# A change to a kernel

A Trainium2 kernel in Tile. Each change is traced through the code before it is run; then its result is given, and at the end why.

## The inputs

From the reference program:

~~~python
D_MODEL = 1024
BATCH = 1
SEQ = 256
DEPTH = 4
GRID_W = 64
CTX_LEN = 256
N_MIXERS = 3
N_ATTN_LAYERS = (DEPTH + 2) // N_MIXERS
N_POOL_LAYERS = (DEPTH + 1) // N_MIXERS
N_RET_LAYERS = DEPTH // N_MIXERS
ATTN_HEADS = 16
ATTN_KV_HEADS = 4
ATTN_GROUP = ATTN_HEADS // ATTN_KV_HEADS
HEAD_DIM = D_MODEL // ATTN_HEADS
WINDOW = 128
ATTN_BLOCK = 128
ROPE_BASE = 10000.0
NEG_INF = -1e30
POOL_WINDOWS = (2, 4, 8, 16)
POOL_GROUPS = len(POOL_WINDOWS)
POOL_GROUP_DIM = D_MODEL // POOL_GROUPS
RET_HEADS = 4
RET_DK = D_MODEL // RET_HEADS
RET_DV = 2 * RET_DK
RET_CHUNK = 128
RET_BWD_OFFSET = 0.5
FFN_HIDDEN = ((8 * D_MODEL + 3 * 256 - 1) // (3 * 256)) * 256
NORM_EPS = 1e-6
kernel_name = 'hybrid_interleaved_dit_block'
_drawn_inputs = setup_inputs
def setup_inputs(seed: int = 0) -> dict:
    key = jax.random.key(seed)
    ks = jax.random.split(key, 20)
    def nrm(k, shape, scale):
        return jax.random.normal(k, shape, jnp.float32) * scale
    qkv_cols = (ATTN_HEADS + 2 * ATTN_KV_HEADS) * HEAD_DIM
    ret_cols = 2 * RET_HEADS * RET_DK + 3 * RET_HEADS * RET_DV
    return {
        'x': nrm(ks[0], (BATCH, SEQ, D_MODEL), 1.0),
        'c': nrm(ks[1], (BATCH, D_MODEL), 1.0),
        'ctx': nrm(ks[2], (BATCH, CTX_LEN, D_MODEL), 1.0),
        'c_ctx': nrm(ks[3], (D_MODEL,), 1.0),
        'ada_w': nrm(ks[4], (DEPTH, D_MODEL, 6 * D_MODEL), 0.5 * D_MODEL ** -0.5),
        'ada_b': nrm(ks[5], (DEPTH, 6 * D_MODEL), 0.02),
        'norm_mix': 1.0 + nrm(ks[6], (DEPTH, D_MODEL), 0.1),
        'norm_ffn': 1.0 + nrm(ks[7], (DEPTH, D_MODEL), 0.1),
        'attn_w_qkv': nrm(ks[8], (N_ATTN_LAYERS, D_MODEL, qkv_cols), D_MODEL ** -0.5),
        'attn_w_o': nrm(ks[9], (N_ATTN_LAYERS, ATTN_HEADS * HEAD_DIM, D_MODEL), (ATTN_HEADS * HEAD_DIM) ** -0.5),
        'attn_q_norm': 1.0 + nrm(ks[10], (N_ATTN_LAYERS, HEAD_DIM), 0.1),
        'attn_k_norm': 1.0 + nrm(ks[11], (N_ATTN_LAYERS, HEAD_DIM), 0.1),
        'attn_sink': nrm(ks[12], (N_ATTN_LAYERS, ATTN_HEADS), 1.0),
        'pool_w': nrm(ks[13], (N_POOL_LAYERS, POOL_GROUPS, POOL_GROUP_DIM, POOL_GROUP_DIM), POOL_GROUP_DIM ** -0.5),
        'pool_scale': 1.0 + nrm(ks[14], (N_POOL_LAYERS, D_MODEL), 0.1),
        'ret_w_in': nrm(ks[15], (N_RET_LAYERS, D_MODEL, ret_cols), D_MODEL ** -0.5),
        'ret_w_o': nrm(ks[16], (N_RET_LAYERS, RET_HEADS * RET_DV, D_MODEL), (RET_HEADS * RET_DV) ** -0.5),
        'ffn_w_gate': nrm(ks[17], (DEPTH, D_MODEL, FFN_HIDDEN), D_MODEL ** -0.5),
        'ffn_w_up': nrm(ks[18], (DEPTH, D_MODEL, FFN_HIDDEN), D_MODEL ** -0.5),
        'ffn_w_down': nrm(ks[19], (DEPTH, FFN_HIDDEN, D_MODEL), FFN_HIDDEN ** -0.5),
    }
def setup_inputs(seed=0):
    import zlib
    import numpy as np
    out = dict(_drawn_inputs(seed))
    spreads = {}
    factors = {'attn_q_norm': 8.0, 'attn_k_norm': 8.0, 'attn_sink': 8.0}
    for name, (base, spread) in spreads.items():
        noise = np.random.default_rng([zlib.crc32(name.encode()), seed]).standard_normal(out[name].shape)
        drawn = base * np.exp(spread * noise) if base else spread * noise
        out[name] = jnp.asarray(drawn.astype(out[name].dtype))
    for name, factor in factors.items():
        out[name] = (out[name] * factor).astype(out[name].dtype)
    return out
~~~

## The kernel

This version passes the check below. Parts that the changes do not touch are left out, as marked.

~~~python
from collections import deque
from contextlib import ExitStack
import numpy as np
import concourse.bass as bass
import concourse.tile as tile
from concourse import mybir
from concourse.masks import make_identity
F32 = mybir.dt.float32
F32R = mybir.dt.float32r
BF16 = mybir.dt.bfloat16
I32 = mybir.dt.int32
AF = mybir.ActivationFunctionType
ALU = mybir.AluOpType
AX = mybir.AxisListType
P = 128
D = 1024
KT = 8
T = 256
NL = 4
HID = 2816
HC = 11
EPS = 1e-6
NT = 386
NS4 = 40
NTAIL = 2
LAT = slice(0, 256)
CTX = slice(256, 512)
STREAM = (LAT, CTX)
ADA_ORDER = (2, 0, 3, 1, 4, 5, 8, 6, 9, 7, 10, 11)
SM_ADAB, SM_NORM, SM_PSC, SM_GAIN, SM_SINK, SM_COS, SM_SIN, SM_C, SM_END = np.cumsum(
    [0, NL * 48, 2 * NL * 8, 8, 2 * 2 * 64, 2 * 16, 128, 128, 16]
).tolist()
def tb_cols(tb):
    return slice(tb * P, (tb + 1) * P)
class Builder:
    def __init__(self, ctx, tc, aps):
        self.tc, self.nc, self.a = tc, tc.nc, aps
        nc = self.nc
        pool = lambda name, **kw: ctx.enter_context(tc.tile_pool(name=name, **kw))
        self.cp = pool("const", bufs=1)
        self.s4p = pool("s4", bufs=1)
        self.scp = pool("sc", bufs=4)
        self.stp = pool("st", bufs=4)
        self.psp = pool("ps", bufs=8, space=bass.MemoryType.PSUM)
        self.s4free = deque(range(NS4))
        self.low = NS4
        self.owner = {}
        self.clock = 0.0
        self.later = []
        self.uid = 0
        self.keys = []
        self.tiles = {}
        self.rawt = {}
        self.ndma = self.nprep = self.ntake = 0
        self.la, self.ra = 3, 2
        self.pend = []
        self.adas = {}
        self.adepth = 4
        self.consts()
    def mark(self, label):
        pass
    def name(self, s):
        self.uid += 1
        return f"{s}_{self.uid}"
    def slot(self, dt=F32, shape=(P, 2, 512)):
        i = self.s4free.popleft()
        self.low = min(self.low, len(self.s4free))
        t = self.s4p.tile(list(shape), dt, tag=f"s4_{i}", name=self.name("s4"), bufs=1)
        self.owner[id(t)] = (i, t)
        return t
    def free(self, *ts):
        for t in ts:
            i, _ = self.owner.pop(id(t))
            self.s4free.append(i)
    def sc(self, dt=F32):
        return self.scp.tile([P, 512], dt, tag="sc", name=self.name("sc"), bufs=3)
    def sd(self, dt=F32):
        return self.scp.tile([P, 256], dt, tag="sd", name=self.name("sd"), bufs=6)
    def qr(self):
        return self.scp.tile([P, 256], F32, tag="qr", name=self.name("qr"), bufs=4)
    def st(self, n, tag, dt=F32, bufs=4):
        return self.stp.tile([P, n], dt, tag=tag, name=self.name(tag), bufs=bufs)
    def ps(self):
        return self.psp.tile([P, 512], F32, tag="ps", name=self.name("ps"), bufs=8)
    def mm(self, out, lhsT, rhs, start, stop):
        self.nc.tensor.matmul(out, lhsT, rhs, start=start, stop=stop, skip_group_check=True)
        n = rhs.free_size()
        self.clock += n * (0.000422 if lhsT.dtype == F32R else 0.0017)
    def tr(self, out, in_):
        self.nc.tensor.transpose(out, in_, self.ident)
        self.clock += 0.109
    def defer(self, dt, fn):
        self.later.append((self.clock + dt, fn))
    def poll(self):
        while self.later and self.later[0][0] <= self.clock:
            self.later.pop(0)[1]()
    def flush(self):
        while self.later:
            self.later.pop(0)[1]()
    def run(self, gen, n=None):
        i = 0
        while n is None or i < n:
            try:
                next(gen)
            except StopIteration:
                return False
            self.poll()
            i += 1
        return True
    def w_dma(self):
        t = self.slot(F32, (P, 1024))
        self.nc.sync.dma_start(t, self.a["wall"][self.ndma])
        self.rawt[self.ndma] = t
        self.ndma += 1
    def w_prep(self):
        i = self.nprep
        while self.ndma <= i:
            self.w_dma()
        raw = self.rawt.pop(i)
        h, lo = self.slot(F32R, (P, 1024)), self.slot(F32R, (P, 1024))
        self.nc.scalar.copy(h, raw)
        self.nc.vector.tensor_tensor(lo, raw, h.bitcast(F32), ALU.subtract)
        self.free(raw)
        self.tiles[i] = (h, lo)
        self.nprep += 1
    def w_pump(self):
        while self.nprep < min(NT, self.ntake + self.la) and len(self.s4free) > 3:
            self.w_prep()
        while self.ndma < min(NT, self.nprep + self.ra) and len(self.s4free) > 1:
            self.w_dma()
    def w_retire(self):
        for i in self.pend:
            self.free(*self.tiles.pop(i))
        self.pend = []
    def take(self, keys, hold=False):
        if not hold:
            self.w_retire()
        out = []
        for k in keys:
            b = len(self.keys)
            self.keys.append(k)
            i = b // 8
            self.ntake = i + 1
            while self.nprep <= i:
                self.w_prep()
            out.append((*self.tiles[i], b % 8))
            if b % 8 == 7:
                self.pend.append(i)
        self.w_pump()
        return out
    @staticmethod
    def blk(b, n=1):
        h, lo, p = b
        s = slice(p * P, (p + n) * P)
        return h[:, s], lo[:, s]
    def mmT(self, out, b, x, first, last):
        h, lo = self.blk(b)
        xh, xl = x
        self.mm(out, h, xh, first, False)
        self.mm(out, lo, xh, False, False)
        self.mm(out, h, xl, False, last)
    def mmR(self, out, x, w, first, last):
        xh, xl = x
        h, lo = w
        self.mm(out, xh, h, first, False)
        self.mm(out, xh, lo, False, False)
        self.mm(out, xl, h, False, last)
    def hx(self, k, cols):
        return self.h[k][:, 0, cols], self.h[k][:, 1, cols]
    def consts(self):
        nc, cp, a = self.nc, self.cp, self.a
        sm = self.small = cp.tile([P, SM_END], F32, name="small")
        nc.sync.dma_start(sm, a["small"])
        x = self.xall = cp.tile([P, KT, 512], F32, name="x")
        self.x = [x[:, k, :] for k in range(KT)]
        self.ident = cp.tile([P, P], F32, name="ident")
        make_identity(nc, self.ident)
        self.identb = cp.tile([P, P], BF16, name="identb")
        nc.vector.tensor_copy(self.identb, self.ident)
        self.maskb = cp.tile([P, 2, P], BF16, name="maskb")
        mraw = self.sd()
        nc.sync.dma_start(mraw, a["mask"])
        nc.vector.tensor_copy(self.maskb, mraw.rearrange("p (a b) -> p a b", a=2))
        self.ones = cp.tile([P, P], F32, name="ones")
        nc.gpsimd.memset(self.ones, 1.0)
        self.inv_d = cp.tile([P, 1], F32, name="inv_d")
        nc.gpsimd.memset(self.inv_d, 1.0 / D)
        self.cond = cp.tile([P, KT, 32], F32, name="cond")
        nc.gpsimd.memset(self.cond, 0.0)
        nc.scalar.activation(self.cond[:, :, 0:2], sm[:, SM_C:SM_END].rearrange("p (k c) -> p k c", c=2), AF.Silu)
        self.nsink = cp.tile([P, 32], F32, name="nsink")
        nc.vector.tensor_scalar(self.nsink, sm[:, SM_SINK:SM_COS], -1.0, None, ALU.mult)
        self.acc = [cp.tile([P, 256], F32, name=f"acc{s}") for s in range(2)]
        self.mods = {}
        self.nacc = [0, 0]
        self.dg, self.rps = {}, {}
    def newton(self, src, n, scale):
        V = self.nc.vector
        y = self.st(8, "ny")[:, :n]
        t = self.st(8, "nt")[:, :n]
        v = src
        if scale is not None:
            v = self.st(8, "nv")[:, :n]
            V.tensor_scalar(v, src, scale, EPS, ALU.mult, ALU.add)
        V.tensor_scalar(y.bitcast(I32), v.bitcast(I32), -0.5, float(0x5F3759DF), ALU.mult, ALU.add)
        for _ in range(3):
            V.scalar_tensor_tensor(t, y, -0.5, y, ALU.mult, ALU.mult)
            V.tensor_tensor(t, t, v, ALU.mult)
            V.scalar_tensor_tensor(y, t, 1.5, y, ALU.add, ALU.mult)
        return y
    def addsq(self, m, s):
        nc = self.nc
        first = self.nacc[s] == 0
        self.nacc[s] = (self.nacc[s] + 1) % KT
        xs = self.x[m][:, STREAM[s]]
        if first:
            nc.scalar.activation(self.acc[s], xs, AF.Square)
        else:
            q = self.sd()
            nc.scalar.activation(q, xs, AF.Square)
            if self.nacc[s] == 2:
                nc.vector.scalar_tensor_tensor(self.acc[s], self.acc[s], 8 * EPS, q, ALU.add, ALU.add)
            else:
                nc.vector.tensor_tensor(self.acc[s], self.acc[s], q, ALU.add)
    def norm1(self, s):
        nc = self.nc
        ps = self.ps()
        for b in range(2):
            self.mm(ps[:, b : b + 1], self.acc[s][:, tb_cols(b)], self.inv_d, True, True)
        self.clock += 0.8
        y = self.newton(ps[:, 0:2], 2, None)
        dg = self.sd()
        for b in range(2):
            nc.vector.tensor_scalar(dg[:, tb_cols(b)], self.ident, y[:, b : b + 1], None, ALU.mult)
        self.dg[s] = dg
    def norm2(self, s, A, B, ks=range(KT)):
        nc = self.nc
        if s == 0 and ks[0] == 0:
            self.h = [self.slot(F32R) for _ in range(KT)]
        if ks[0] == 0:
            ps = self.ps()
            for b in range(2):
                self.mm(ps[:, tb_cols(b)], self.ones, self.dg[s][:, tb_cols(b)], True, True)
            self.rps[s] = ps
        ps = self.rps[s]
        c = STREAM[s]
        for k in ks:
            hH, hL = self.h[k][:, 0, c], self.h[k][:, 1, c]
            xs, hf = self.sd(), self.sd()
            nc.vector.tensor_tensor(xs, self.x[k][:, c], ps[:, 0:256], ALU.mult)
            a_, b_ = A[:, k, s : s + 1], B[:, k, s : s + 1]
            nc.scalar.activation(hH, xs, AF.Identity, bias=b_, scale=a_)
            if k % 2 == 0:
                nc.vector.tensor_scalar(hf, xs, a_, b_, ALU.mult, ALU.add)
            else:
                nc.scalar.activation(hf, xs, AF.Identity, bias=b_, scale=a_)
            nc.vector.tensor_tensor(hL, hf, hH.bitcast(F32), ALU.subtract)
    def free_h(self):
        self.free(*self.h)
        self.h = None
    def boundary(self, ctail, A, B, lhead, chead, ctx=True, fill=()):
        if ctail is not None:
            self.run(ctail, 3)
        self.norm1(0)
        self.norm2(0, A, B)
        if ctail is not None:
            self.run(ctail)
        if ctx:
            self.norm1(1)
            self.norm2(1, A, B)
        self.mark(f"head.{self.uid}")
        self.run(lhead)
        if ctx:
            self.run(chead)
        for l, n in fill:
            self.run(self.ada_gen(l, n))
    def xupd(self, m, ps, s, gate, sq=False):
        c = STREAM[s]
        xs = self.x[m][:, c]
        self.nc.vector.scalar_tensor_tensor(xs, ps, gate[:, m, s : s + 1], xs, ALU.mult, ALU.add)
        if sq:
            self.addsq(m, s)
    def sec(self, l, i):
        return self.mods[l][:, i * 8 : (i + 1) * 8, :]
    def ada_state(self, l):
        if l not in self.adas:
            mod = self.cp.tile([P, 48, 2], F32, tag="mod", name=self.name("mod"), bufs=2)
            A = [self.cp.tile([P, KT, 2], F32, tag=f"A{w}", name=self.name("A"), bufs=2) for w in range(2)]
            self.mods[l] = mod
            self.mods[(l, "A", 0)], self.mods[(l, "A", 1)] = A
            self.adas[l] = {"flight": deque(), "issued": 0, "done": 0}
        return self.adas[l]
    def ada_issue(self, l, depth):
        a = self.ada_state(l)
        while a["issued"] < 48 and len(a["flight"]) < depth:
            ci, q = ADA_ORDER[a["issued"] // 4], a["issued"] % 4
            t = self.slot()
            self.nc.sync.dma_start(t, self.a["adaw"][l, ci, q].rearrange("p (k n) -> p k n", k=2))
            a["flight"].append(t)
            a["issued"] += 1
    def ada_gen(self, l, upto):
        nc, sm = self.nc, self.small
# ... lines 303 to 354 left out
    def ffn(self, l, ctail, ctx, bfill=(), fill=(), mid=None):
        nc = self.nc
        A, B, G = self.mods[(l, "A", 1)], self.sec(l, 3), self.sec(l, 5)
        cols = slice(0, 512) if ctx else LAT
# ... lines 359 to 361 left out
        def step():
            nonlocal nstep
            nstep += 1
            if nstep % 2 == 0:
                while fills and not self.run(fills[0], 1):
                    fills.pop(0)
        def wkeys(nm, j):
            return [(f"ffn_w_{nm}", l, ((k * P, P),), j * P) for k in range(KT)]
        def chunk(bg, bu, c, g):
            pg, pu = self.ps(), self.ps()
            n = c.stop - c.start
            for pt, bs in ((pg, bg), (pu, bu)):
                for k in range(KT):
                    self.mmT(pt[:, :n], bs[k], self.hx(k, c), k == 0, k == KT - 1)
                    yield
            sg = self.sc()
            nc.scalar.activation(sg[:, :n], pg[:, :n], AF.Silu)
            nc.vector.tensor_tensor(sg[:, :n], sg[:, :n], pu[:, :n], ALU.mult)
            nc.scalar.copy(g[:, 0, c], sg[:, :n])
            nc.vector.tensor_tensor(g[:, 1, c], sg[:, :n], g[:, 0, c].bitcast(F32), ALU.subtract)
        def down_part(bs, c, ps):
            n = c.stop - c.start
            for j in range(HC):
                self.mmT(ps[:, :n], bs[j], (gs[j][:, 0, c], gs[j][:, 1, c]), j == 0, j == HC - 1)
                yield
# ... lines 387 to 391 left out
                def head(c):
                    if not held:
                        self.w_retire()
                        for j in range(2):
                            held.append((self.take(wkeys("gate", j), True), self.take(wkeys("up", j), True)))
                    for j in range(2):
                        if len(gs) <= j:
                            gs.append(self.slot(F32R))
                        yield from chunk(*held[j], c, gs[j])
# ... lines 401 to 435 left out
        held = {m: self.take(dk(m), True) for m in range(KT - ntail, KT)}
        for f in fills:
            self.run(f)
        def tail(s):
            for m in range(KT - ntail, KT):
                ps = self.ps()
                yield from down_part(held[m], STREAM[s], ps)
                self.xupd(m, ps[:, 0:256], s, G, True)
            if s == 1:
                self.free(*gs)
# ... lines 446 to 474 left out
    def rope_tables(self, slot):
        nc, sm = self.nc, self.small
        V = nc.vector
# ... lines 478 to 480 left out
        for w in range(2):
            o = SM_GAIN + (slot * 2 + w) * 64
            g = self.cp.tile([P, 64], F32, tag=f"rg{w}", name=self.name("rg"), bufs=1)
            V.tensor_scalar(g, sm[:, o : o + 64], 0.125 if w == 0 else 1.0, None, ALU.mult)
            c = self.cp.tile([P, 2, 64], F32, tag=f"rc{w}", name=self.name("rc"), bufs=1)
            s = self.cp.tile([P, 2, 64], F32, tag=f"rs{w}", name=self.name("rs"), bufs=1)
# ... lines 487 to 495 left out
    def qk_prep(self, ps, tb, tabs, ss):
        nc = self.nc
        V = nc.vector
# ... lines 499 to 519 left out
    def attention(self, l, slot, ctail, need_ctx, bfill=(), fill=()):
        nc = self.nc
        V = nc.vector
        self.ada_state(l)
        A, B, G = self.mods[(l, "A", 0)], self.sec(l, 0), self.sec(l, 2)
        qtab, ktab = self.rope_tables(slot)
        KK, VT = [], []
# ... lines 527 to 532 left out
        held = []
        kr = {}
        ssk = self.st(16, "ssk", bufs=1)
        def kfin(s):
            rk = self.newton(ssk[:, s * 8 : s * 8 + 8], 8, 1.0 / 64)
            for i in range(2):
                o = kr[2 * s + i].rearrange("p (h d) -> p h d", d=64)
                V.tensor_tensor(o, o, rk[:, i * 4 : i * 4 + 4].unsqueeze(2).broadcast_to([P, 4, 64]), ALU.mult)
            self.defer(1.5, lambda: ktr(s))
# ... lines 542 to 557 left out
        def kv(tb):
            ps = self.ps()
            for k in range(KT):
                self.mmR(ps, self.hx(k, tb_cols(tb)), self.blk(held[4 * k], 4), k == 0, k == KT - 1)
                yield
            vv = VT[tb // 2][:, tb % 2, :].rearrange("p (g t d) -> p g t d", g=4, t=2)
            pv = ps[:, 256:512].rearrange("p (g d) -> p g d", g=4)
            nc.scalar.copy(vv[:, :, 0, :], pv)
            V.tensor_tensor(vv[:, :, 1, :], pv, vv[:, :, 0, :].bitcast(F32), ALU.subtract)
            kr[tb] = self.qk_prep(ps[:, 0:256], tb, ktab, ssk[:, tb * 4 : tb * 4 + 4])
            if tb % 2 == 1:
                kfin(tb // 2)
        def setup():
            if not held:
                self.w_retire()
                held.extend(self.take(kvkeys, True))
                KK.extend(self.slot(F32R) for _ in range(4))
                VT.extend(self.slot(F32R) for _ in range(2))
        def head(s):
            setup()
            for tb in (2 * s, 2 * s + 1):
                yield from kv(tb)
# ... lines 580 to 585 left out
        def step():
            while fgen and not self.run(fgen[0], 1):
                fgen.pop(0)
        tbs = range(4) if need_ctx else range(2)
        ssq = self.st(64, "ssq", bufs=1)
        rq = self.cp.tile([P, 4, 4, 4], F32, tag="rq", name=self.name("rq"), bufs=1)
        Q = {}
# ... lines 593 to 632 left out
        def fill(n):
            while n > 0 and fills:
                if self.run(fills[0], 1):
                    n -= 1
                else:
                    fills.popleft()
        Y = {}
# ... lines 640 to 726 left out
        def wo_blocks(gp, m):
            ks = []
            for hh in range(4):
                rows = tuple((((2 * gp + i) * 4 + hh) * 64, 64) for i in range(2))
                ks.append(("attn_w_o", slot, rows, m * P))
            return ks
        acols = slice(0, 512) if need_ctx else LAT
        def yx(gp, hh, c):
            h, lo = Y[gp, hh // 2]
            return h[:, hh % 2, c], lo[:, hh % 2, c]
        def wo_half0():
            for m in range(KT):
                bs = self.take(wo_blocks(0, m))
                ps = self.ps()
                n = acols.stop
                for hh in range(4):
                    self.mmT(ps[:, :n], bs[hh], yx(0, hh, acols), hh == 0, hh == 3)
                    yield
                for s in range(2 if need_ctx else 1):
                    self.xupd(m, ps[:, STREAM[s]], s, G)
            self.free(*Y[0, 0], *Y[0, 1])
# ... lines 748 to 786 left out
        def tail(s):
            c = STREAM[s]
            for m in range(KT):
                ps = self.ps()
                for hh in range(4):
                    self.mmT(ps[:, 0:256], heldo[m][hh], yx(1, hh, c), hh == 0, hh == 3)
                    yield
                self.xupd(m, ps[:, 0:256], s, G, True)
            if s == 1 or not need_ctx:
                self.free(*Y[1, 0], *Y[1, 1])
        self.run(tail(0))
        return tail(1) if need_ctx else None
    def pool_prep(self):
        nc = self.nc
        self.pm = []
        for i in range(2):
            raw = self.slot()
            nc.sync.dma_start(raw, self.a["pm"][i])
            h, lo = self.slot(F32R), self.slot(F32R)
            nc.scalar.copy(h, raw)
            nc.vector.tensor_tensor(lo, raw, h.bitcast(F32), ALU.subtract)
            self.free(raw)
            self.pm.append((h, lo))
    def pool(self, l, ctail, bfill):
        nc = self.nc
        A, B = self.mods[(l, "A", 0)], self.sec(l, 0)
        G = self.cp.tile([P, KT, 2], F32, name="pgate")
        nc.vector.tensor_tensor(
            G, self.sec(l, 2), self.small[:, SM_PSC : SM_PSC + 8].unsqueeze(2).broadcast_to([P, KT, 2]), ALU.mult
        )
        held = []
        U = {}
        def head(s):
            if not held:
                self.w_retire()
                held.extend(
                    self.take(
                        [("pool_w", g, ((kk * P, P),), c * P) for g in range(4) for kk in range(2) for c in range(2)], True
                    )
                )
            for tb in (2 * s, 2 * s + 1):
                U[tb] = (self.slot(F32R, (P, 1024)), self.slot(F32R, (P, 1024)))
                for half in range(2):
                    ps = self.ps()
                    for gg in range(2):
                        g = 2 * half + gg
                        for kk in range(2):
                            self.mmR(
                                ps[:, gg * 256 : (gg + 1) * 256], self.hx(2 * g + kk, tb_cols(tb)),
                                self.blk(held[4 * g + 2 * kk], 2), kk == 0, kk == 1,
                            )
                            yield
                    c = slice(half * 512, (half + 1) * 512)
                    uh, ul = U[tb]
                    nc.scalar.copy(uh[:, c], ps)
                    nc.vector.tensor_tensor(ul[:, c], ps, uh[:, c].bitcast(F32), ALU.subtract)
        self.mark(f"{l}.pool.bound")
        self.boundary(ctail, A, B, head(0), head(1), True, bfill)
        self.free_h()
        self.mark(f"{l}.pool.y")
        def tail(s):
            for m in range(KT):
                g, dt = m // 2, m % 2
                ps = self.ps()
                ph, pl = (z[:, g % 2, :] for z in self.pm[g // 2])
                for i in range(2):
                    u = U[2 * s + i]
                    c = slice(g * 256 + dt * P, g * 256 + (dt + 1) * P)
                    r = slice(i * 256, (i + 1) * 256)
                    self.mm(ps[:, 0:256], u[0][:, c], ph[:, r], i == 0, False)
                    self.mm(ps[:, 0:256], u[1][:, c], ph[:, r], False, False)
                    self.mm(ps[:, 0:256], u[0][:, c], pl[:, r], False, i == 1)
                    yield
                self.xupd(m, ps[:, 0:256], s, G, True)
            self.free(*U[2 * s], *U[2 * s + 1])
            if s == 1:
                self.free(*self.pm[0], *self.pm[1])
        self.run(tail(0))
        return tail(1)
    def retention(self, l, ctail, bfill=(), fill=()):
        nc = self.nc
        V = nc.vector
        A, B, G = self.mods[(l, "A", 0)], self.sec(l, 0), self.sec(l, 2)
        VV, SG, Z = {}, {}, {}
        def wide(col):
            return [("ret_w_in", 0, ((k * P, P),), col + c * P) for k in range(KT) for c in range(4)]
        def narrow(col):
            return [("ret_w_in", 0, ((k * P, P),), col) for k in range(KT)]
        def proj(held, tb, done):
            ps = self.ps()
            for k in range(KT):
                self.mmR(ps, self.hx(k, tb_cols(tb)), self.blk(held[4 * k], 4), k == 0, k == KT - 1)
                yield
            done(tb, ps)
        def vdone(hd):
            def f(tb, ps):
                t = VV[hd, tb] = self.slot(F32R)
                nc.scalar.copy(t[:, 0, :], ps)
                V.tensor_tensor(t[:, 1, :], ps, t[:, 0, :].bitcast(F32), ALU.subtract)
            return f
        def gdone(hd, w):
            def f(tb, ps):
                if tb % 2 == 0:
                    SG[hd, w, tb // 2] = self.slot()
                nc.scalar.activation(SG[hd, w, tb // 2][:, tb % 2, :], ps, AF.Silu)
            return f
        held0 = []
        def head(s):
            if not held0:
                self.w_retire()
                held0.extend(self.take(wide(2048), True))
            for tb in (2 * s, 2 * s + 1):
                yield from proj(held0, tb, vdone(0))
# ... lines 900 to 905 left out
        def step():
            while fgen and not self.run(fgen[0], 1):
                fgen.pop(0)
# ... lines 909 to 911 left out
        QK = {}
# ... lines 913 to 933 left out
        def strips(hd):
            t = self.slot()
            nc.sync.dma_start(t, self.a["strips"][hd])
            return t
        PM = {}
        FWD = {
# ... lines 940 to 943 left out
        BWD = {
# ... lines 945 to 948 left out
        def scores(hd, sts):
            qt, kt = QK[hd, 0], QK[hd, 1]
            pss = [self.ps() for _ in range(3)]
            def acc(out, kc, qc):
                for i in range(2):
                    kh, kl = kt[i][:, 0, kc], kt[i][:, 1, kc]
                    qh, ql = qt[i][:, 0, qc], qt[i][:, 1, qc]
                    self.mm(out, kh, qh, i == 0, False)
                    self.mm(out, kl, qh, False, False)
                    self.mm(out, kh, ql, False, i == 1)
# ... lines 959 to 981 left out
        def pblock(hd, w, jb, tb):
            tiles = PM[hd, w]
            if jb >= 2:
                t = tiles[jb - 2]
                c = tb_cols(tb)
            else:
                t = tiles[2]
                c = slice(jb * 256 + tb * P, jb * 256 + (tb + 1) * P)
            return t[:, 0, c], t[:, 1, c]
        KEYS = (
# ... lines 992 to 1027 left out
        def ztr(hd):
            Z[hd] = [self.slot(F32R) for _ in range(4)]
            for v in range(4):
                pt = self.ps()
                for tb in range(4):
                    self.tr(pt[:, tb_cols(tb)], SG[hd, 0, tb // 2][:, tb % 2, tb_cols(v)])
                z = Z[hd][v]
                nc.scalar.copy(z[:, 0, :], pt)
                V.tensor_tensor(z[:, 1, :], pt, z[:, 0, :].bitcast(F32), ALU.subtract)
                yield
            self.free(SG[hd, 0, 0], SG[hd, 0, 1])
        def wokeys(hd, m):
            return [("ret_w_o", 0, ((hd * 512 + v * P, P),), m * P) for v in range(4)]
        def wo(hd):
            for m in range(KT):
                bs = self.take(wokeys(hd, m))
                ps = self.ps()
                for v in range(4):
                    self.mmT(ps, bs[v], (Z[hd][v][:, 0, :], Z[hd][v][:, 1, :]), v == 0, v == 3)
                    yield
                for s in range(2):
                    self.xupd(m, ps[:, STREAM[s]], s, G)
            self.free(*Z[hd])
        for hd in range(4):
            sts = strips(hd)
# ... lines 1053 to 1062 left out
            for w in range(2):
                held = self.take(wide(4096 + w * 2048 + hd * 512))
                for tb in range(4):
                    self.run(proj(held, tb, gdone(hd, w)))
                    if w == 0 and tb == 0:
                        self.run(scores(hd, sts))
            if hd == 3:
# ... lines 1070 to 1072 left out
            self.mark(f"{l}.ret.after{hd}")
        self.free(rtab)
        while fgen:
            step()
        self.run(ztr(3))
        self.w_retire()
        held = [self.take(wokeys(3, m), True) for m in range(KT)]
        def tail(s):
            c = STREAM[s]
            for m in range(KT):
                ps = self.ps()
                for v in range(4):
                    self.mmT(ps[:, 0:256], held[m][v], (Z[3][v][:, 0, c], Z[3][v][:, 1, c]), v == 0, v == 3)
                    yield
                self.xupd(m, ps[:, 0:256], s, G, True)
            if s == 1:
                self.free(*Z[3])
        self.run(tail(0))
        return tail(1)
    def build(self):
        tail = self.attention(0, 0, None, True, (), ((0, 12),))
        tail = self.ffn(0, tail, True, ((1, 2),), ((1, 6),), self.pool_prep)
        tail = self.pool(1, tail, ((1, 10),))
        tail = self.ffn(1, tail, True, ((1, 12), (2, 1)), ((2, 4),))
        tail = self.retention(2, tail, ((2, 7),), ((2, 10),))
        tail = self.ffn(2, tail, True, ((2, 12), (3, 1)), ((3, 4),))
        tail = self.attention(3, 1, tail, False, ((3, 7),), ((3, 10),))
        self.ffn(3, tail, False, ((3, 12),))
        self.w_retire()
        assert len(self.keys) == NT * 8, len(self.keys) / 8
def build(tc, aps):
    with ExitStack() as ctx:
        b = Builder(ctx, tc, aps)
        b.build()
    return b.keys
def shape_constants():
    out = {}
    p = np.arange(128)
    t = np.arange(T, dtype=np.float32)
    nf = 16
    inv = (10000.0 ** (-np.arange(nf, dtype=np.float32) / nf)).astype(np.float32)
    row = np.floor(t / 64).astype(np.float32)
    col = (t % 64).astype(np.float32)
    ang = np.concatenate([row[:, None] * inv, col[:, None] * inv], -1).astype(np.float32)
    cos, sin = np.cos(ang), np.sin(ang)
    cos2 = np.concatenate([cos, cos], -1)
    sin2 = np.concatenate([-sin, sin], -1)
    lay = lambda z: z.reshape(2, 128, 64).transpose(1, 0, 2).reshape(128, 128)
    m = np.zeros((128, 2, 128), np.float32)
    q, j = p[:, None], p[None, :]
    m[:, 0, :][j > q] = -1e30
    m[:, 1, :][j < q] = -1e30
    rinv = (10000.0 ** (-np.linspace(0.0, 1.0, 128, dtype=np.float32))).astype(np.float32)
    rang = (rinv[:, None] * t[None, :]).astype(np.float32)
    out["cos"], out["sin"], out["mask"] = lay(cos2), lay(sin2), m.reshape(128, 256)
    out["rcos"], out["rsin"] = np.cos(rang), np.sin(rang)
    strips = np.zeros((8, 128, 512), np.float64)
    c = np.arange(512)[None, :]
    for h in range(4):
        lf = np.log1p(-(2.0 ** (-5.0 - h)))
        lb = np.log1p(-(2.0 ** (-5.5 - h)))
        df = c - p[:, None]
        db = p[:, None] + 384 - c
        strips[2 * h] = np.where(df >= 0, np.exp(np.maximum(df, 0) * lf), 0.0) / 16
        strips[2 * h + 1] = np.where(db >= 0, np.exp(np.maximum(db, 0) * lb), 0.0) / 16
    out["strips"] = strips.astype(np.float32)
    pm = np.zeros((4, T, T), np.float64)
    for g, w in enumerate((2, 4, 8, 16)):
        for i in range(T):
            lo, hi = max(i - w // 2, 0), min(i + w // 2, T)
            pm[g, lo:hi, i] = 1.0 / (hi - lo)
            pm[g, i, i] -= 1.0
    out["pm"] = pm.reshape(4, 2, 128, T).transpose(0, 2, 1, 3).reshape(4, 128, 512).astype(np.float32)
    return out
def host_layout(inp):
    con = shape_constants()
    f = lambda a: np.ascontiguousarray(a, dtype=np.float32)
    xT = np.concatenate([np.asarray(inp["x"])[0], np.asarray(inp["ctx"])[0]], 0).T
    xin = f(xT.reshape(KT, 128, 512).transpose(1, 0, 2))
    cc = np.stack([np.asarray(inp["c"])[0], np.asarray(inp["c_ctx"])], -1)
    part = lambda a: np.moveaxis(np.asarray(a).reshape(-1, 128), 1, 0)
    rep = lambda a: np.broadcast_to(np.asarray(a).reshape(1, -1), (128, np.asarray(a).size))
    gains = np.stack([np.asarray(inp["attn_q_norm"]), np.asarray(inp["attn_k_norm"])], 1)
    small = f(np.concatenate([
        part(inp["ada_b"]),
        part(inp["norm_mix"]),
# ... lines 1159 to 1162 left out
        con["cos"], con["sin"],
        cc.reshape(KT, 128, 2).transpose(1, 0, 2).reshape(128, 16),
    ], 1))
    ada = np.asarray(inp["ada_w"]).reshape(NL, 4, 2, 128, 12, 512).transpose(0, 4, 1, 3, 2, 5)
    return {
        "small": small,
        "xin": xin,
        "adaw": f(ada.reshape(NL, 12, 4, 128, 1024)),
        "pm": f(con["pm"].reshape(2, 2, 128, 512).transpose(0, 2, 1, 3)),
        "mask": f(con["mask"]),
        "rtab": f(np.concatenate([con["rcos"], con["rsin"]], 1)),
        "strips": f(con["strips"].reshape(4, 2, 128, 512).transpose(0, 2, 1, 3)),
# ... lines 1175 to 1188 left out
def kernel(**inputs):
# ... lines 1190 to 1195 left out
    aps = {n: nc.dram_tensor(n, s, F32, kind="ExternalInput").ap() for n, s in shapes.items()}
    aps["out"] = nc.dram_tensor("out_0_dram", (D, T), F32, kind="ExternalOutput").ap()
# ... lines 1198 to 1204 left out
~~~

## The check

Each version is built for the chip and then run in the instruction-level simulator with its race detector on. The run must end, and the outputs must be finite and agree with the reference within bounds. A version can fail by a data race, a semaphore race, a deadlock, NaN or inf, wrong values, a read of memory that it has not written, or a refusal by the build. The simulator fills memory that was never written with NaN and refuses most reads of bytes that still belong to an earlier tile. Tile gives a tile its slot at its first write; tiles of one tag take their slots in the order in which the code first writes them, while other ready work may be reordered; a deadlock over slots is found when the kernel is built.

## Change 1, to the kernel above

~~~diff
--- before.py
+++ after.py
@@ -1,3 +1,4 @@
+import heapq
 from collections import deque
 from contextlib import ExitStack
 import numpy as np
@@ -32,11 +33,315 @@
 ).tolist()
 def tb_cols(tb):
     return slice(tb * P, (tb + 1) * P)
+class Buf:
+    __slots__ = ("pool", "key", "shape", "dtype", "psum", "const", "real", "left", "bank", "seen")
+    def __init__(self, pool, key, shape, dtype, psum, const):
+        self.pool, self.key, self.shape, self.dtype = pool, key, shape, dtype
+        self.psum, self.const = psum, const
+        self.real = self.bank = None
+        self.left = 0
+        self.seen = False
+def _axes(side):
+    out, grp = [], None
+    for tok in side.replace("(", " ( ").replace(")", " ) ").split():
+        if tok == "(":
+            grp = []
+        elif tok == ")":
+            out.append(grp)
+            grp = None
+        elif grp is not None:
+            grp.append(tok)
+        else:
+            out.append([tok])
+    return out
+class View:
+    __slots__ = ("buf", "ops", "p0", "p1", "idx", "dtype", "_mask", "_real")
+    def __init__(self, buf, ops, p0, p1, idx, dtype):
+        self.buf, self.ops, self.p0, self.p1, self.idx, self.dtype = buf, ops, p0, p1, idx, dtype
+        self._mask = self._real = None
+    @property
+    def shape(self):
+        return (self.p1 - self.p0,) + self.idx.shape
+    def free_size(self):
+        return self.idx.size
+    def _new(self, op, idx, p0=None, p1=None, dtype=None):
+        return View(
+            self.buf, self.ops + (op,), self.p0 if p0 is None else p0, self.p1 if p1 is None else p1, idx,
+            dtype or self.dtype,
+        )
+    def __getitem__(self, key):
+        if not isinstance(key, tuple):
+            key = (key,)
+        a, b, _ = key[0].indices(self.p1 - self.p0)
+        return self._new(("get", key), self.idx[key[1:]], self.p0 + a, self.p0 + b)
+    def rearrange(self, pat, **sizes):
+        lhs, rhs = (_axes(x)[1:] for x in pat.split("->"))
+        dims, names = [], []
+        for grp, n in zip(lhs, self.idx.shape):
+            known = int(np.prod([sizes[g] for g in grp if g in sizes])) if len(grp) > 1 else 1
+            for g in grp:
+                d = n if len(grp) == 1 else sizes.get(g, n // known)
+                dims.append(d)
+                names.append(g)
+                sizes.setdefault(g, d)
+        idx = self.idx.reshape(dims)
+        order = [g for grp in rhs for g in grp]
+        idx = idx.transpose([names.index(g) for g in order])
+        idx = idx.reshape([int(np.prod([sizes[g] for g in grp])) for grp in rhs])
+        given = {k: v for k, v in sizes.items() if k in pat}
+        keep = {}
+        for grp in lhs:
+            if len(grp) > 1:
+                for g in grp[:-1]:
+                    keep[g] = given[g]
+        return self._new(("rearrange", pat, keep), idx)
+    def unsqueeze(self, ax):
+        return self._new(("unsqueeze", ax), np.expand_dims(self.idx, ax - 1))
+    def broadcast_to(self, shape):
+        return self._new(("broadcast_to", tuple(shape)), np.broadcast_to(self.idx, tuple(shape[1:])))
+    def bitcast(self, dt):
+        return self._new(("bitcast", dt), self.idx, dtype=dt)
+    def mask(self):
+        if self._mask is None:
+            if self.buf.psum:
+                self._mask = 1
+            else:
+                cols = 0
+                for g in np.unique(self.idx // 32).tolist():
+                    cols |= 1 << g
+                self._mask = 0
+                for q in range(self.p0 // 32, (self.p1 - 1) // 32 + 1):
+                    self._mask |= cols << (256 * q)
+        return self._mask
+    def real(self):
+        if self._real is None:
+            ap = self.buf.real
+            for op in self.ops:
+                if op[0] == "get":
+                    ap = ap[op[1]]
+                elif op[0] == "rearrange":
+                    ap = ap.rearrange(op[1], **op[2])
+                elif op[0] == "broadcast_to":
+                    ap = ap.broadcast_to(list(op[1]))
+                else:
+                    ap = getattr(ap, op[0])(op[1])
+            self._real = ap
+        return self._real
+class Op:
+    __slots__ = ("eng", "name", "args", "kw", "views", "succ", "npred", "ready", "cost", "prio", "bufs", "start", "lat", "opens")
+WAIT = 140
+FULL = (1 << 1024) - 1
+class Recorder:
+    def __init__(self, tc):
+        self.tc = tc
+        self.ops = []
+        self.state = {}
+        self.count = {}
+        self.bias = 0
+        self.pools = {}
+        for e in ("tensor", "vector", "scalar", "gpsimd", "sync"):
+            setattr(self, e, _Eng(self, e))
+    def tile(self, pool, shape, dtype, tag, bufs=1, const=False):
+        psum = pool == "ps"
+        if psum:
+            key = None
+        else:
+            n = self.count.get((pool, tag), 0)
+            self.count[pool, tag] = n + 1
+            key = (pool, f"{tag}_{n % bufs}")
+        b = Buf(pool, key, list(shape), dtype, psum, const)
+        idx = np.arange(int(np.prod(shape[1:]))).reshape(shape[1:])
+        return View(b, (), 0, shape[0], idx, dtype)
+    def record(self, eng, name, args, kw):
+        op = Op()
+        op.eng, op.name, op.args, op.kw = eng, name, args, kw
+        op.succ, op.npred, op.ready, op.start = [], 0, 0, None
+        op.prio = len(self.ops) + self.bias
+        writes, reads = [], []
+        first = True
+        for a in args:
+            if isinstance(a, View):
+                (writes if first else reads).append(a)
+            first = False
+        for k, a in kw.items():
+            if isinstance(a, View):
+                (writes if k in ("accum_out", "out") else reads).append(a)
+        op.views = (writes, reads)
+        op.bufs = []
+        op.opens = None
+        preds = {}
+        for w, vs in ((False, reads), (True, writes)):
+            for v in vs:
+                b = v.buf
+                b.left += 1
+                op.bufs.append(b)
+                m = v.mask()
+                key = b.key if not b.psum else b
+                st = self.state.setdefault(key, [b, [], []])
+                if st[0] is not b:
+                    assert not b.seen, ("an old tile is used again", b.key, b.shape)
+                    old = {o: 1 for lst in st[1:] for _, o in lst}
+                    st[0], st[1], st[2] = b, [(FULL, o) for o in old], []
+                if not b.seen:
+                    b.seen = True
+                    assert w, ("a tile is read before it is written", b.key)
+                    if b.psum:
+                        op.opens = b
+                for mm, o in st[1]:
+                    if mm & m:
+                        preds[o] = 1
+                if w:
+                    for mm, o in st[2]:
+                        if mm & m:
+                            preds[o] = 1
+                    st[1] = [(x & ~m, o) for x, o in st[1] if x & ~m] + [(m, op)]
+                    st[2] = [(x & ~m, o) for x, o in st[2] if x & ~m]
+                elif not b.const:
+                    st[2].append((m, op))
+        preds.pop(op, None)
+        for o in preds:
+            o.succ.append(op)
+        op.npred = len(preds)
+        op.cost, op.lat = self.price(op)
+        self.ops.append(op)
+    def price(self, op):
+        w, r = op.views
+        e, name = op.eng, op.name
+        if e == "tensor":
+            if name == "transpose":
+                return 109, 180
+            n = r[1].free_size()
+            if r[0].dtype == F32R:
+                return max(109, n * 0.422), 180
+            if r[0].dtype == BF16:
+                return max(56, n * 0.422), 180
+            if r[0].shape[1] == 32:
+                return 229, 180
+            return max(107, n * 1.69), 180
+        if e == "sync":
+            return 60, 0
+        if e == "gpsimd":
+            return 300, WAIT
+        n = max(v.free_size() for v in w[:1] + r)
+        ptr = sum(1 for v in r if v.free_size() == 1) if n > 1 else 0
+        ps = any(v.buf.psum for v in w + r)
+        if e == "vector":
+            fast = not ps and name in ("tensor_scalar", "tensor_copy") and n > 16
+            return 69 + n * (0.52 if fast else 1.04) + 60 * ptr, WAIT
+        acc = 93 if "accum_out" in op.kw else 0
+        return (51 if ps else 93) + n * 0.833 + 93 * ptr + acc, WAIT
+    def schedule(self):
+        engs = ("tensor", "vector", "scalar", "sync", "gpsimd")
+        free = dict.fromkeys(engs, 0.0)
+        fut = {e: [] for e in engs}
+        avail = {e: [] for e in engs}
+        banks = [(0.0, i) for i in range(8)]
+        blocked = []
+        dma_free = 0.0
+        order = []
+        for op in self.ops:
+            if op.npred == 0:
+                heapq.heappush(fut[op.eng], (0.0, op.prio, id(op), op))
+        todo = len(self.ops)
+        while todo:
+            best = None
+            for e in engs:
+                if avail[e]:
+                    s = free[e]
+                elif fut[e]:
+                    s = max(free[e], fut[e][0][0])
+                else:
+                    continue
+                if best is None or s < best[0]:
+                    best = (s, e)
+            assert best is not None, "the schedule is stuck"
+            now, e = best
+            while fut[e] and fut[e][0][0] <= now:
+                _, p, i, op = heapq.heappop(fut[e])
+                heapq.heappush(avail[e], (p, i, op))
+            _, _, op = heapq.heappop(avail[e])
+            if op.opens is not None:
+                b = op.opens
+                if not banks:
+                    blocked.append(op)
+                    continue
+                if banks[0][0] > now:
+                    heapq.heappush(fut[e], (banks[0][0], op.prio, id(op), op))
+                    continue
+                b.bank = heapq.heappop(banks)[1]
+            op.start = now
+            todo -= 1
+            order.append(op)
+            end = now + op.cost
+            free[e] = end
+            done = end
+            if e == "sync":
+                size = op.views[0][0] if op.views[0] else op.views[1][0]
+                nb = size.free_size() * 4 * 128
+                t = max(now + 700, dma_free)
+                dma_free = t + nb / 358.0
+                done = dma_free + 1300
+            for b in op.bufs:
+                b.left -= 1
+                if b.psum and b.left == 0:
+                    heapq.heappush(banks, (done + 100, b.bank))
+                    for o in blocked:
+                        heapq.heappush(fut["tensor"], (done + 100, o.prio, id(o), o))
+                    blocked = []
+            for o in op.succ:
+                same = o.eng == e
+                if e == "tensor":
+                    r = end if same else end + op.lat
+                elif e == "sync":
+                    r = now + 1 if same else done
+                else:
+                    r = done + op.lat
+                if o.ready < r:
+                    o.ready = r
+                o.npred -= 1
+                if o.npred == 0:
+                    heapq.heappush(fut[o.eng], (o.ready, o.prio, id(o), o))
+        self.total = max(free.values())
+        return order
+    def emit(self, order):
+        nc = self.tc.nc
+        for op in order:
+            for v in op.views[0] + op.views[1]:
+                b = v.buf
+                if b.real is None:
+                    if b.psum:
+                        b.real = self.pools["ps"].tile(b.shape, b.dtype, tag=f"ps{b.bank}", name=self.fresh(), bufs=1)
+                    else:
+                        b.real = self.pools[b.pool].tile(b.shape, b.dtype, tag=b.key[1], name=self.fresh(), bufs=1)
+            real = lambda a: a.real() if isinstance(a, View) else a
+            args = [real(a) for a in op.args]
+            kw = {k: real(a) for k, a in op.kw.items()}
+            if op.name == "identity":
+                make_identity(nc, args[0])
+            else:
+                getattr(getattr(nc, op.eng), op.name)(*args, **kw)
+    def fresh(self):
+        self.count["names"] = self.count.get("names", 0) + 1
+        return f"t{self.count['names']}"
+class _Eng:
+    def __init__(self, rec, eng):
+        self.rec, self.eng = rec, eng
+    def __getattr__(self, name):
+        def call(*args, **kw):
+            self.rec.record(self.eng, name, args, kw)
+        return call
+class _Pool:
+    def __init__(self, rec, name):
+        self.rec, self.name = rec, name
+    def tile(self, shape, dtype, tag=None, name=None, bufs=1, const=False):
+        return self.rec.tile(self.name, shape, dtype, tag or name, bufs, const)
 class Builder:
     def __init__(self, ctx, tc, aps):
-        self.tc, self.nc, self.a = tc, tc.nc, aps
+        self.nc, self.a = Recorder(tc), aps
         nc = self.nc
-        pool = lambda name, **kw: ctx.enter_context(tc.tile_pool(name=name, **kw))
+        def pool(name, **kw):
+            nc.pools[name] = ctx.enter_context(tc.tile_pool(name=name, **kw))
+            return _Pool(nc, name)
         self.cp = pool("const", bufs=1)
         self.s4p = pool("s4", bufs=1)
         self.scp = pool("sc", bufs=4)
@@ -81,7 +386,7 @@
     def st(self, n, tag, dt=F32, bufs=4):
         return self.stp.tile([P, n], dt, tag=tag, name=self.name(tag), bufs=bufs)
     def ps(self):
-        return self.psp.tile([P, 512], F32, tag="ps", name=self.name("ps"), bufs=8)
+        return self.psp.tile([P, 512], F32, tag="ps")
     def mm(self, out, lhsT, rhs, start, stop):
         self.nc.tensor.matmul(out, lhsT, rhs, start=start, stop=stop, skip_group_check=True)
         n = rhs.free_size()
@@ -169,26 +474,26 @@
         return self.h[k][:, 0, cols], self.h[k][:, 1, cols]
     def consts(self):
         nc, cp, a = self.nc, self.cp, self.a
-        sm = self.small = cp.tile([P, SM_END], F32, name="small")
+        sm = self.small = cp.tile([P, SM_END], F32, name="small", const=True)
         nc.sync.dma_start(sm, a["small"])
         x = self.xall = cp.tile([P, KT, 512], F32, name="x")
         self.x = [x[:, k, :] for k in range(KT)]
-        self.ident = cp.tile([P, P], F32, name="ident")
-        make_identity(nc, self.ident)
-        self.identb = cp.tile([P, P], BF16, name="identb")
+        self.ident = cp.tile([P, P], F32, name="ident", const=True)
+        nc.gpsimd.identity(self.ident)
+        self.identb = cp.tile([P, P], BF16, name="identb", const=True)
         nc.vector.tensor_copy(self.identb, self.ident)
-        self.maskb = cp.tile([P, 2, P], BF16, name="maskb")
+        self.maskb = cp.tile([P, 2, P], BF16, name="maskb", const=True)
         mraw = self.sd()
         nc.sync.dma_start(mraw, a["mask"])
         nc.vector.tensor_copy(self.maskb, mraw.rearrange("p (a b) -> p a b", a=2))
-        self.ones = cp.tile([P, P], F32, name="ones")
+        self.ones = cp.tile([P, P], F32, name="ones", const=True)
         nc.gpsimd.memset(self.ones, 1.0)
-        self.inv_d = cp.tile([P, 1], F32, name="inv_d")
+        self.inv_d = cp.tile([P, 1], F32, name="inv_d", const=True)
         nc.gpsimd.memset(self.inv_d, 1.0 / D)
         self.cond = cp.tile([P, KT, 32], F32, name="cond")
         nc.gpsimd.memset(self.cond, 0.0)
         nc.scalar.activation(self.cond[:, :, 0:2], sm[:, SM_C:SM_END].rearrange("p (k c) -> p k c", c=2), AF.Silu)
-        self.nsink = cp.tile([P, 32], F32, name="nsink")
+        self.nsink = cp.tile([P, 32], F32, name="nsink", const=True)
         nc.vector.tensor_scalar(self.nsink, sm[:, SM_SINK:SM_COS], -1.0, None, ALU.mult)
         self.acc = [cp.tile([P, 256], F32, name=f"acc{s}") for s in range(2)]
         self.mods = {}
@@ -229,7 +534,7 @@
             self.mm(ps[:, b : b + 1], self.acc[s][:, tb_cols(b)], self.inv_d, True, True)
         self.clock += 0.8
         y = self.newton(ps[:, 0:2], 2, None)
-        dg = self.sd()
+        dg = self.acc[s]
         for b in range(2):
             nc.vector.tensor_scalar(dg[:, tb_cols(b)], self.ident, y[:, b : b + 1], None, ALU.mult)
         self.dg[s] = dg
@@ -1104,6 +1409,9 @@
     with ExitStack() as ctx:
         b = Builder(ctx, tc, aps)
         b.build()
+        order = b.nc.schedule()
+        with tc.manual_schedule():
+            b.nc.emit(order)
     return b.keys
 def shape_constants():
     out = {}
~~~

### Trace

1. The diff, hunk by hunk.
 - `import heapq` is added.
 - `Buf`, `View` and `_axes` are added: symbolic tiles, an index array per view, and a bit mask per access.
 - `Recorder` is added: `tile`, `record`, `price`, `schedule`, `emit`. Its tags become `tag_0..tag_{bufs-1}` and `ps0..ps7`, each with bufs=1.
 - `_Eng` and `_Pool` are proxies, and `Builder.nc` becomes the recorder.
 - `ps()` drops its name and bufs.
 - `consts` gains `const=True` on small, ident, identb, maskb, ones, inv_d and nsink, and records `identity`.
 - `norm1` sets `dg = self.acc[s]` in place of an `sd` tile.
 - `build` schedules the ops and emits them under `tc.manual_schedule()`.

2. Does the `dg` alias destroy data still needed? `norm1(0)` records two matmuls that read acc[0] columns 0:128 and 128:256 into `ps[:, 0:1]` and `ps[:, 1:2]`. `newton` reads both columns, then `tensor_scalar(dg[:, tb_cols(b)], self.ident, y...)` overwrites acc[0]. Each write comes after both matmuls through ps and y, and a write-after-read edge is recorded too. `norm2` reads dg only when `ks[0] == 0`. In `boundary` that call follows at once.

3. The next writer of acc[0] is `addsq` with `nacc == 0`, an `activation(self.acc[s], xs, AF.Square)` over all 256 columns, so no diagonal value survives into the next sum. `run(ctail, 3)` ahead of `norm1(0)` touches only acc[1], and `norm1(1)` comes after the whole ctail. `start`, which makes the first sums, is left out. Within the printed calls acc holds only one meaning at a time.

4. Are dependencies missed by the masks? SBUF masks use `idx // 32` with a shift of `256 * q`. The widest tile is x: 8 × 512 = 4096 elements, 128 groups, below 256. small has 192+64+8+256+32+128+128+16 = 824 elements, 26 groups. Four quadrants × 256 = 1024 bits, which is FULL. The printed bitcasts keep 4 bytes. Rounding to 32 only adds edges.

5. Edge bookkeeping: a read takes preds from `st[1]`; a write takes them from `st[1]` and `st[2]`, then trims the covered bits. Trimmed ops precede the new writer, so later accesses inherit the order. For an in-place op such as `xupd`, reads are entered first, the op finds itself in `st[2]`, and `preds.pop(op, None)` removes it. Const tiles omit reads, but are never rewritten after their setup.

6. Is an output taken for a read? The first positional View is a write; `out` and `accum_out` are writes; `bias` and `scale` Views are reads. For a DMA to DRAM, the first argument is no View, `first` turns False, and the SBUF source falls into reads. DRAM inputs are only read in the printed lines.

7. Slot reuse: `w_prep` frees `raw` and a later `slot()` takes, say, index 5. Both tiles carry key `("s4", "s4_5_0")`. On the new tile's first access `st[0] is not b`, and all remaining accessors become FULL preds of that write. The emitted order therefore has every access of the old tile before the first write of the new one, so a bufs=1 tag can be granted.

8. Rings: sd has 6 keys by `n % bufs`. In `norm2` k=0 takes two keys, k=1 two, k=2 two, and k=3 returns to the first; xs and hf die in their own iteration. `addsq` uses q at once. The one printed sd tile that outlived a run of later sd tiles was dg, across the eight pairs of `norm2`, and it now lives in acc. sc in `chunk` has no yield between write and last use. mod and A have two keys: layer 2 takes layer 0's, first written after ffn 0's tail has ended inside pool's boundary.

9. qr has 4 keys and `kr[0..3]` occupies four until the deferred `ktr`. A fifth qr recorded too early would trip `an old tile is used again`. `qk_prep`, `qgen` and `ktr` are left out, so this stays undecided.

10. PSUM banks: `opens` marks the first write, and that op takes a bank only when one is free. `b.left` counts every view of the tile, and the bank returns only at zero. So the previous tile on `ps3`, for instance, has all its ops in `order` before the next opener. Eight tags of one bank each fit the eight banks of 2 KiB that the Trainium skill gives.

11. Can accumulation groups interleave within a bank? Every PSUM mask is 1, so writes to one tile keep program order. In pool's head the six matmuls of gg=0 end before the `start` of gg=1, at columns 256:512. The Trainium skill says a first matmul clears written-bits over the whole bank, on the 32-partition quadrants it writes, without touching data; gg=0 is complete by then, so its sums stand. `norm1`'s two single-matmul columns stand for the same reason.

12. Two readers of one bank, such as `scalar.copy(uh[:, c], ps)` and `tensor_tensor(ul[:, c], ps, ...)`: the DVE op also needs uh, an edge ACT → DVE. Elsewhere the semaphores are still Tile's, which serializes two engines on one bank.

13. Can `schedule` stick? SBUF edges run from earlier to later program order, hence no cycle. Banks are the only extra resource. With eight open tiles all waiting behind a blocked opener, `assert best is not None` would fire. Ready ops go by program position, weight lookahead is bounded by `la` (3 tiles when first set), and blocked openers are requeued on every release. Nothing printed forms such a ring, though the full order cannot be worked by hand.

14. Does the emitted order create a hang? An op is appended only after `npred` reaches 0, and each engine's stream is a subsequence of that one order. Every data, slot and bank wait points backward in it.

15. View replay: `"p (k c) -> p k c"` with c=2 on 16 columns gives known=2, k=8, and `keep` = {k: 8}. `"p (g t d)"` with g=4, t=2 on 512 gives d=64. `unsqueeze(2)` turns (4,) into (4,1), broadcast to (4,64). A whole-tile View replays as the tile itself, as code passed it earlier. `free_size`, `dtype` and `shape` exist.

16. `make_identity(nc, args[0])` runs at emission with the real nc, and `identb` has an edge on it. `owner[id(t)]` keeps t alive, so ids cannot repeat while held. Space: the slots of each ring become separate tags of the same size, and dg's sd use disappears; no growth.

17. Weighing: no printed line yields a race, a stale read or a changed value. The riskiest new access is the write of `dg` into `self.acc[s]`, closed by the y dependency on both matmuls and by the full-width Square that restarts the sum. Remaining risk is a recorder assertion in the left-out attention code or a stuck bank order, both build refusals. The forecast is a pass.

Verdict before the run: it passes the check (chance of passing: 79 in 100).

### Result

The version passed the check.

## Why change 1 passed

A near version deadlocked:

~~~text
DeadlockException: Deadlock detected!
Tile t3110_17117 (needed by I-17118, InstDMACopy from kernel.py::323) is waiting for a slot of tag 's4_2_0' of pool 's4' (bufs=1); all of that tag's slots are held by t3006_16479.
Tile t3102_17078 (needed by I-17079, InstTensorScalarPtr from kernel.py::323) is waiting for a slot of tag 'sd_0' of pool 'sc' (bufs=1); all of that tag's slots are held by t3092_17028.
If the tiles on a line above must be live at the same time, raise bufs= for their tag or give some of them another tag.
  line 1507, in kernel: with tile.TileContext(nc) as tc:
~~~

From that version to this one:

~~~diff
--- before.py
+++ after.py
@@ -131,4 +131,5 @@
     __slots__ = ("eng", "name", "args", "kw", "views", "succ", "npred", "ready", "cost", "prio", "bufs", "start", "lat", "opens")
 WAIT = 140
+FULL = (1 << 1024) - 1
 class Recorder:
     def __init__(self, tc):
@@ -180,8 +181,6 @@
                 if st[0] is not b:
                     assert not b.seen, ("an old tile is used again", b.key, b.shape)
-                    for lst in st[1:]:
-                        for _, o in lst:
-                            preds[o] = 1
-                    st[0], st[1], st[2] = b, [], []
+                    old = {o: 1 for lst in st[1:] for _, o in lst}
+                    st[0], st[1], st[2] = b, [(FULL, o) for o in old], []
                 if not b.seen:
                     b.seen = True
~~~

The easiest place to break is the handover of a slot key to a new tile. Tags are emitted with `bufs=1`, so the safe order has every emitted access of the old tile precede any access of the new one. Many tiles are written in parts: in `vdone`, `t[:, 0, :]` by the scalar engine and `t[:, 1, :]` by the vector engine; in `norm2`, the halves of `h` by stream.

The near version gave the old accessors as predecessors only to the first recorded access, then set `st[0], st[1], st[2] = b, [], []`. A later write to another part of the new tile found no overlapping entry. If its own inputs were ready, the scheduler could place it before the old tile's last use. Its message fits: `t3110_17117` waits for 's4_2_0' held by `t3006_16479`, and `t3102_17078` for 'sd_0' held by `t3092_17028`. Which part-write was placed too early is not named; likely one of this kind.

Here `[(FULL, o) for o in old]` stays in `st[1]`. Each write trims only its own bits through `x & ~m`, so the first touch of every remaining part still meets the old accessors. The rule comes from the code and the deadlock message: with one slot per tag, the emitted order is safe if it closes the old tile before any part of the next opens.

On a chip. No chip run of this version is shown, and a pass in the simulator leaves that open.

The trace in hindsight. The forecast was right. Step 7 decided it and reached the right line, but gave only part of the reason: "FULL preds of that write" also describes what the near version did for the first recorded write. The protection is that the entries remain for writes to other parts. Step 17 accordingly placed the main risk elsewhere.

Step 8 is false in "outlived a run of later sd tiles was dg, across the eight pairs". In `norm2` the matmuls reading `self.dg[s]` are recorded before the loop that takes the first `xs, hf` pair, so in the printed `boundary` path it spans zero pairs.

The pass settles the doubts of steps 9 and 13: no recorder assertion fired and the bank order did not stick. Steps 3 and 9 rested partly on left-out lines.

To carry over. When a kernel records its own order and gives each tag one slot, check that the old tile's accessors precede the first access to every part of the new tile, not only its first recorded write.
